# A change to a kernel

A Trainium2 kernel in raw Bass. Each change is traced through the code before it is run; then its result is given, and at the end why.

## The inputs

From the reference program:

~~~python
D_MODEL = 1024
BATCH = 1
SEQ = 256
DEPTH = 2
GRID_W = 64
CTX_LEN = 256
N_MIXERS = 2
N_ATTN_LAYERS = (DEPTH + 1) // 2
N_POOL_LAYERS = DEPTH // 2
N_MOD = 6
N_HEADS = 8
HEAD_DIM = 64
V_DIM = 2 * HEAD_DIM
ROPE_THETA = 10000.0
Q_BLOCK = 128
POOL_WINDOWS = (2, 4, 8, 16)
N_POOL_GROUPS = 4
POOL_GROUP_DIM = D_MODEL // N_POOL_GROUPS
N_EXPERTS = 32
N_EXPERT_GROUPS = 4
EXPERTS_PER_GROUP = N_EXPERTS // N_EXPERT_GROUPS
TOP_K = 2
D_EXPERT = D_MODEL // 2
MOE_BLOCK = 256
NORM_EPS = 1e-6
kernel_name = 'hybrid_diffattn_pool_moe_dit'
_drawn_inputs = setup_inputs
def setup_inputs(seed: int = 0) -> dict:
    key = jax.random.key(seed)
    ks = jax.random.split(key, 26)
    f32 = jnp.float32
    D = D_MODEL
    G = POOL_GROUP_DIM
    def nrm(k, shape, scale):
        return jax.random.normal(k, shape, f32) * scale
    return {
        'x': nrm(ks[0], (BATCH, SEQ, D), 1.0),
        'c': nrm(ks[1], (BATCH, D), 1.0),
        'ctx': nrm(ks[2], (BATCH, CTX_LEN, D), 1.0),
        'c_ctx': nrm(ks[3], (D,), 1.0),
        'ada_w': nrm(ks[4], (DEPTH, D, N_MOD * D), 0.5 * D ** -0.5),
        'ada_b': nrm(ks[5], (DEPTH, N_MOD * D), 0.01),
        'norm1_g': 1.0 + nrm(ks[6], (DEPTH, D), 0.05),
        'norm2_g': 1.0 + nrm(ks[7], (DEPTH, D), 0.05),
        'attn_w_in': nrm(ks[8], (N_ATTN_LAYERS, D, 3 * D), D ** -0.5),
        'attn_w_out': nrm(ks[9], (N_ATTN_LAYERS, N_HEADS * V_DIM, D), (N_HEADS * V_DIM) ** -0.5),
        'attn_q_gain': 1.0 + nrm(ks[10], (N_ATTN_LAYERS, HEAD_DIM), 0.05),
        'attn_k_gain': 1.0 + nrm(ks[11], (N_ATTN_LAYERS, HEAD_DIM), 0.05),
        'attn_lq1': nrm(ks[12], (N_ATTN_LAYERS, HEAD_DIM), 0.1),
        'attn_lk1': nrm(ks[13], (N_ATTN_LAYERS, HEAD_DIM), 0.1),
        'attn_lq2': nrm(ks[14], (N_ATTN_LAYERS, HEAD_DIM), 0.1),
        'attn_lk2': nrm(ks[15], (N_ATTN_LAYERS, HEAD_DIM), 0.1),
        'attn_sub_gain': 1.0 + nrm(ks[16], (N_ATTN_LAYERS, V_DIM), 0.05),
        'pool_w_in': nrm(ks[17], (N_POOL_LAYERS, D, D), D ** -0.5),
        'pool_w_group': nrm(ks[18], (N_POOL_LAYERS, N_POOL_GROUPS, G, G), G ** -0.5),
        'pool_scale': 1.0 + nrm(ks[19], (N_POOL_LAYERS, D), 0.1),
        'pool_w_out': nrm(ks[20], (N_POOL_LAYERS, D, D), D ** -0.5),
        'router_w': nrm(ks[21], (D, N_EXPERTS), D ** -0.5),
        'router_b': nrm(ks[22], (N_EXPERTS,), 0.01),
        'moe_w_gate': nrm(ks[23], (DEPTH, N_EXPERTS, D, D_EXPERT), D ** -0.5),
        'moe_w_up': nrm(ks[24], (DEPTH, N_EXPERTS, D, D_EXPERT), D ** -0.5),
        'moe_w_down': nrm(ks[25], (DEPTH, N_EXPERTS, D_EXPERT, D), D_EXPERT ** -0.5),
    }
def setup_inputs(seed=0):
    import zlib
    import numpy as np
    out = dict(_drawn_inputs(seed))
    spreads = {}
    factors = {'attn_q_gain': 5.665, 'attn_lq2': 8.0, 'router_b': 3.139}
    for name, (base, spread) in spreads.items():
        noise = np.random.default_rng([zlib.crc32(name.encode()), seed]).standard_normal(out[name].shape)
        drawn = base * np.exp(spread * noise) if base else spread * noise
        out[name] = jnp.asarray(drawn.astype(out[name].dtype))
    for name, factor in factors.items():
        out[name] = (out[name] * factor).astype(out[name].dtype)
    return out
~~~

## The kernel

This version passes the check below. Parts that the changes do not touch are left out, as marked.

~~~python
import math
from contextlib import ExitStack
import numpy as np
import concourse.bass as bass
from concourse import mybir
F32 = mybir.dt.float32
BF16 = mybir.dt.bfloat16
F32R = mybir.dt.float32r
I32 = mybir.dt.int32
ALU = mybir.AluOpType
ACT = mybir.ActivationFunctionType
AX = mybir.AxisListType.X
P = 128
D = 1024
KC = D // P
SEQ = 256
NT = SEQ // P
# ... lines 18 to 21 left out
NE, NG, PER_G = 32, 4, 8
FF = 512
SLOTS = 64
OVER = (2 * SEQ) // (SLOTS + 1)
PAIR = 2 * SLOTS
BODY = 6
TURNS = NE // BODY
# ... lines 29 to 50 left out
LATE = (8, 11)
TURN = {i: n for n, i in enumerate((0, 1, 2, 3, 4, 5, 6, 7, 9, 10, 8, 11))}
# ... lines 53 to 68 left out
    half = HD // 2
# ... lines 70 to 79 left out
def program(nc, x_d, ctx_d, ada_w, ada_b, w_in, w_out, pool_in, pool_grp, pool_out, router_w,
            w_gate, w_up, w_down, vec_d, row_d, const_d, rope_d, inv_n_d, out_d):
    stack = ExitStack()
    with stack:
# ... lines 84 to 90 left out
                nc.sbuf_tensor("LO", [P, 2048], F32R) as LO, nc.sbuf_tensor("AFTER_LO", [P, 1536], F32), \
                nc.sbuf_tensor("PICK", [P, 512], F32R) as PICK:
            pass
        KQH = sb("KQH", 10240)
        KT = KQH[:, 0:4096]
        QT = KQH[:, 4096:6144]
        HT = KQH[:, 6144:10240]
        TMP = sb("TMP", 2048)
# ... lines 99 to 106 left out
        PS = stack.enter_context(nc.psum_tensor("PS", [P, 8, 512], F32))
        def bank(i, n=1):
            return PS[:, i, :] if n == 1 else PS[:, i:i + n, :].rearrange("p b n -> p (b n)")
# ... lines 110 to 119 left out
        acc_of = {3: ring[:, work + 6144:work + 7168], 5: ring[:, work + 3072:work + 4096], 7: ring[:, work + 5120:work + 6144]}
# ... lines 121 to 133 left out
        probs = ring[:, work + 1024:work + 3072].rearrange("p (b m n) -> p b m n", b=2, m=2)
        wmix = ring[:, work + 3072:work + 4096].rearrange("p (b n) -> p b n", b=2)
        wT = ring[:, work + 4096:work + 5120].rearrange("p (b c n) -> p b c n", b=2, c=4)
        o_sb = ring[:, work + 5120:work + 6144].rearrange("p (b n) -> p b n", b=8)
        ctx_sb = TMP[:, :].rearrange("p (t d) -> p t d", t=NT)
# ... lines 139 to 145 stand in the diff
        slot = [ring[:, 12288 * i:12288 * (i + 1)] for i in range(3)]
        gu_w = [s[:, 0:8192].rearrange("p (a k f) -> p a k f", k=KC, a=2) for s in slot]
        dn_w = [s[:, 8192:12288].rearrange("p (c n) -> p c n", c=4) for s in slot]
        dn_rows = [s[:, 8192:12288].rearrange("p (a b n) -> p a b n", a=2, b=2) for s in slot]
        xd0 = 2048
        dense = KQH[:, xd0:xd0 + 4096].rearrange("p (k n) -> p k n", k=KC)
        xhi = HI[:, :].rearrange("p (t d) -> p t d", t=NT)
        xlo = LO[:, :].rearrange("p (t d) -> p t d", t=NT)
        xw = [KT[:, 512 * b:512 * b + 512].rearrange("p (k n) -> p k n", k=KC) for b in range(2)]
        res_t = QT[:, 0:512]
        rw = rope_g[:, 0:256].rearrange("p (k e) -> p k e", k=KC)
        part_lg = QT[:, 1792:2048]
        rbias2 = rope_g[:, 256:288]
        x_cols = [x_sb[:, t, :].rearrange("p (q k) -> p k q", k=KC) for t in range(NT)]
        sg = HT[:, 2048:2304].rearrange("p (t n) -> p t n", t=NT)
        t_sb = HT[:, 2560:3072]
        silu_sb = HT[:, 3072:3328]
        h_sb = HT[:, 3328:3584]
# ... lines 164 to 167 left out
        y_sb = TMP[:, 0:1024]
        route = sb("route", 20)
        pos, gate, pcur, dpos, dpos2 = (route[:, 4 * i:4 * i + 4] for i in range(5))
        first_slot = HT[:, 2304:2304 + NE + 8].bitcast(I32)
        mhalf = sb("mhalf", 16)
        def rt(i, n=64):
            return TMP[:, 64 * i:64 * i + n]
        def t2(ap):
            return ap.rearrange("p (t e) -> p t e", t=NT)
        acc_of |= {8: QT[:, 512:1536], 11: TMP[:, 1024:2048]}
        late_w = {n: ap.rearrange("p (k n) -> p k n", k=4) for n, ap in (((8, 0), slot[1][:, 0:4096]), ((8, 1), KT),
                                                                      ((11, 0), slot[0][:, 8192:12288]), ((11, 1), slot[0][:, 8192:12288]))}
        pool_w = slot[2][:, 0:8192].rearrange("p (k n) -> p k n", k=KC)
        grp_w = slot[2][:, 8192:10240].rearrange("p (g i n) -> p g i n", g=4, i=2)
        pout_w = slot[0][:, 0:8192].rearrange("p (k n) -> p k n", k=KC)
        dT = KQH[:, 2064:4112].rearrange("p (b t) -> p b t", b=8)
        y1T = HT[:, 2048:4096].rearrange("p (b t) -> p b t", b=8)
        up = QT[:, 16:16 + 2 * UP].rearrange("p (i t) -> p i t", i=2)
        pool_sum = [TMP[:, 1024:1024 + 2 * UP].rearrange("p (i t) -> p i t", i=2),
                    QT[:, 16 + 2 * UP:16 + 4 * UP].rearrange("p (i t) -> p i t", i=2)]
        root_diag = QT[:, 1104:1104 + SEQ]
        root_row = QT[:, 1360:1360 + SEQ]
        shift_u = QT[:, 1616:1616 + KC]
        squares_out = HT[:, 2048:3072]
        inv_n = TMP[:, 0:1024].rearrange("p (g t) -> p g t", g=4)
# ... lines 193 to 199 left out
            return stat[:, 50 + 10 * b + i:50 + 10 * b + i + n]
        def inv_z(u, m, n=1):
            return stat[:, 2 * (u % 4) + m:2 * (u % 4) + m + n]
        oss, oms = stat[:, 18:34], stat[:, 34:50]
        def col(l, what):
# ... lines 205 to 211 stand in the diff
        def fin_bank(i):
            return 0
        def bias_col(i):
            l, p = divmod(i, 6)
            c = V_ADA + 8 * (4 * l + COL_PARTS.index(p))
            return vec[:, c:c + 8]
        const_in, rows_in, vec_in, x_in, ctx_in = (sem(n) for n in ("const_in", "rows_in", "vec_in", "x_in", "ctx_in"))
        rw_in, bias0_in, bias1_in = sem("rw_in"), sem("bias0_in"), sem("bias1_in")
# ... lines 220 to 225 left out
        mod_mm, mod_raw, mod_fin, mod_used, ada_acc = (sem(n) for n in ("mod_mm", "mod_raw", "mod_fin", "mod_used", "ada_acc"))
# ... lines 227 to 238 left out
        class Layer:
            def __init__(self, l):
                self.l = l
                self.gu_in = [sem(f"gu_in{l}_{i}") for i in range(3)]
                self.gu2_in = [sem(f"gu2_in{l}_{i}") for i in range(3)]
                self.gu_half = sem(f"gu_half{l}")
                self.dn_in = [sem(f"dn_in{l}_{i}") for i in range(3)]
                (self.slots_known, self.picked, self.chosen, self.sg_ready, self.xg_done, self.xs_v, self.xs_a, self.xw_ready, self.gu_done,
                 self.silu_done, self.h_ready, self.tr_done, self.t_ready, self.dn_done, self.y_v, self.acc_done) = (
                    sem(f"{n}{l}") for n in ("slots_known", "picked", "chosen", "sg_ready", "xg_done", "xs_v", "xs_a", "xw_ready", "gu_done",
                                             "silu_done", "h_ready", "tr_done", "t_ready", "dn_done", "y_v", "acc_done"))
                self.ov_in, self.ov_pe, self.ov_act, self.ov_dve, self.ov_xw, self.ov_acc = (sem(f"ov_{n}{l}") for n in ("in", "pe", "act", "dve", "xw", "acc"))
            def slot(self, e):
                return (e + self.l) % 3
# ... lines 253 to 256 left out
        def _(sp):
            def rows_of(w, c0, n):
                return w.rearrange("(k p) n -> p k n", p=P)[:, :, c0:c0 + n]
            def load_expert(L, e, s, freed=False):
                for part in range(2):
                    if freed:
                        sp.wait_ge((L.gu_half, L.gu_done)[part], e - 2)
                    for a, w in enumerate((w_gate, w_up)):
                        sp.dma_start(gu_w[s][:, a, 4 * part:4 * part + 4, :],
                                     w[L.l, e].rearrange("(p k) f -> p k f", p=P)[:, 4 * part:4 * part + 4, :]
                                     ).then_inc((L.gu_in, L.gu2_in)[part][s], 16)
                if freed:
                    sp.wait_ge(L.dn_done, e - 2)
                sp.dma_start(dn_rows[s], w_down[L.l, e].rearrange("(a p b) n -> p a b n", a=2, b=2)).then_inc(L.dn_in[s], 16)
            sp.dma_start(vec[:, :], vec_d).then_inc(vec_in, 16)
            sp.dma_start(x_sb, x_d[0].rearrange("(t p) d -> p t d", p=P)).then_inc(x_in, 16)
            def load_columns(i, half, u):
                sp.dma_start(unit(u)[:, :, 512 * half:512 * half + 512],
                             rows_of(ada_w[i // 6], D * (i % 6) + 512 * half, 512)).then_inc(unit_in[u][half], 16)
# ... lines 276 to 284 left out
            for part in range(2):
                for i in range(2):
                    load_columns(i, part, i)
                sp.dma_start(unit(2)[:, 4 * part:4 * part + 4, :],
                             w_in[0, 512 * part:512 * part + 512, D:2 * D].rearrange("(k p) n -> p k n", p=P)).then_inc(unit_in[2][part], 16)
# ... lines 290 to 296 left out
            sp.dma_start(unit(0), rows_of(w_in[0], 0, D)).then_inc(w_in_s["q"], 16)
            sp.wait_ge(ada_acc, 4)
            sp.dma_start(unit(1), rows_of(w_in[0], 2 * D, D)).then_inc(w_in_s["v"], 16)
# ... lines 300 to 312 left out
            sp.dma_start(unit(2), rows_of(w_out[0], 0, D)).then_inc(w_in_s["o"], 16)
# ... lines 314 to 320 left out
            sp.wait_ge(mod_used, 10)
# ... lines 322 to 325 left out
            for L in layers:
# ... lines 327 to 331 left out
                if L.l == 0:
                    sp.wait_ge(L.gu_done, 30)
                    sp.wait_ge(L.dn_done, 30)
                    sp.dma_start(pool_w, rows_of(pool_in[0], 0, D)).then_inc(pin_in, 16)
                    sp.dma_start(grp_w, pool_grp[0].rearrange("g (i p) n -> p g i n", p=P)).then_inc(pin_in, 16)
                    sp.wait_ge(L.gu_done, 31)
                    sp.wait_ge(L.dn_done, 31)
                    sp.dma_start(pout_w, rows_of(pool_out[0], 0, D)).then_inc(pout_in, 16)
                sp.wait_ge(L.gu_done, NE)
                sp.wait_ge(L.dn_done, NE)
                sp.wait_ge(routed, L.l + 1)
                n_ov = sp.value_load(ov_info[0:1, OVER:OVER + 1], min_val=0, max_val=OVER)
                with sp.If(n_ov > 0):
                    with sp.Fori(0, OVER) as i:
                        with sp.If(i < n_ov):
                            sp.wait_ge(L.dn_done, NE + i)
                            e = sp.value_load(ov_info[0:1, bass.ds(i, 1)], min_val=0, max_val=NE - 1)
                            s = ov_slot[L.l]
                            sp.dma_start(gu_w[s][:, 0], w_gate[L.l, bass.ds(e, 1)].rearrange("o (p k) f -> p (o k) f", p=P)).then_inc(L.ov_in, 16)
                            sp.dma_start(gu_w[s][:, 1], w_up[L.l, bass.ds(e, 1)].rearrange("o (p k) f -> p (o k) f", p=P)).then_inc(L.ov_in, 16)
                            sp.dma_start(dn_rows[s], w_down[L.l, bass.ds(e, 1)].rearrange("o (a p b) n -> p (o a) b n", a=2, b=2)).then_inc(L.ov_in, 16)
                    sp.wait_ge(L.ov_acc, 1)
                if L.l == 0:
                    L1 = layers[1]
                    sp.wait_ge(L.acc_done, 4)
                    sp.dma_start(TMP[:, 0:1024], inv_n_d[0].partition_broadcast(P)).then_inc(invn_in, 16)
                    load_late(11, 0)
                    load_expert(L1, 0, L1.slot(0))
# ... lines 360 to 362 left out
                    load_expert(L1, 1, L1.slot(1))
                    sp.wait_ge(po_done, 4)
                    sp.wait_ge(ada_acc, 16)
                    load_expert(L1, 2, L1.slot(2))
        @block.gpsimd
        def _(pool):
# ... lines 369 to 373 left out
            inverse_root(0, ms0[:, 0:2])
            inverse_root(1, ms0[:, 2:4])
            for n in range(6):
                inverse_root(2 + n, msk)
            for g in range(4):
# ... lines 379 to 402 stand in the diff
                    pool.wait_ge(L.gu_done, NE)
                    with pool.Fori(0, OVER) as i:
                        with pool.If(i < n_ov):
                            pool.wait_ge(L.dn_done, NE + i)
                            window(i + NE, 0).then_inc(L.ov_xw, 1)
# ... lines 408 to 416 left out
        def _(pe):
            mm, tr = nc.tensor.matmul, nc.tensor.transpose
            def ada_mm(i, u):
                if i == 0:
                    pe.wait_ge(silu_c, 1)
                else:
                    pe.wait_ge(mod_used, TURN[i])
                for half in range(2):
                    pe.wait_ge(unit_in[u][half], 16 * UNIT_LOADS[u].index(i) + 16)
                    for c in range(2):
                        for j in range(4):
                            k = 2 * j + c
                            ins = mm(PS[32 * j:32 * j + 32, half, :], ccols[:, 32 * k:32 * k + 32],
# ... lines 430 to 451 left out
            def fin_start(i):
                pe.wait_ge(ada_acc, 14 + 2 * LATE.index(i) if i in LATE else 2 * (i - 1))
                pe.wait_ge(mod_used, TURN[i])
# ... lines 455 to 468 left out
            def first_blocks(half):
                for i in range(2):
                    if half:
                        pe.wait_ge(mod_used, 1)
# ... lines 473 to 543 left out
            def scores(u):
# ... lines 545 to 547 left out
                elif u == 7:
                    pe.wait_ge(mod_used, 10)
# ... lines 550 to 649 left out
            def route_products(L):
# ... lines 651 to 669 left out
                mm(PS[:, 3, 0:32], ones, chosen[:, 1, :], start=False, stop=True).then_inc(rt_cnt, 1)
                mm(PS[:, 2, 0:32], ones, chosen[:, 1, :], start=True, stop=False)
                mm(PS[:, 2, 0:32], tri, chosen[:, 0, :], start=False, stop=True)
                mm(PS[:, 2, 32:64], tri, chosen[:, 1, :], start=True, stop=True).then_inc(rt_cnt, 1)
                stay_busy(2, 7)
            def add_zero(last):
                z = ccols[:, :].bitcast(BF16)
                for b in range(4):
                    ins = mm(bank(b), z[:, 0:128], z[:, :], start=not last, stop=last, skip_group_check=True)
                return ins
            def gather_high(half, k, t):
                part = xhi[:, t, P * k:P * k + P]
                mm(gather_bank(half, k), part, picked[:, t, :], start=t == 0, stop=False)
            def gather_low(half, k, t):
                part = xlo[:, t, P * k:P * k + P]
                return mm(gather_bank(half, k), part, picked[:, t, :], start=False, stop=t == NT - 1)
            def gate_up(s, xs, ks):
                for k in ks:
                    for f in range(2):
                        ins = mm(PS[64 * f:64 * f + 64, 4, :], xs[:, k, 0:SLOTS],
                                 gu_w[s][:, :, k, 256 * f:256 * f + 256], start=k == 0, stop=k == KC - 1)
                return ins
            def transposes(s2):
                if s2 is not None:
                    for t in range(NT):
                        tr(PS[:, 5, P * t:P * t + P], s2[:, t, :], ident)
                for c in range(2):
                    ins = tr(PS[:, 5, 256 + P * c:256 + P * c + P], h_sb[:, P * c:P * c + P], ident)
                return ins
            def down(s):
                for c in range(4):
                    a, b = divmod(c, 2)
                    lhs = t_sb[:, 256 + P * b + 64 * a:256 + P * b + 64 * a + 64]
                    for f in range(2):
# ... lines 704 to 717 stand in the diff
                        mm(bank(2 * t + f), t_sb[:, P * t:P * t + P], y_sb[:, 512 * f:512 * f + 512], start=False, stop=False,
                           skip_group_check=True)
            def experts(L):
                pe.wait_ge(L.picked, 1)
                pe.wait_ge(lo_ready, 2 * L.l + 1)
                for k in range(4):
                    gather_high(0, k, 0)
                    gather_low(0, k, 0)
                pe.wait_ge(L.picked, 2)
                pe.wait_ge(xn_ready, 2 * L.l + 2)
                for k in range(4):
                    gather_high(0, k, 1)
                pe.wait_ge(lo_ready, 2 * L.l + 2)
                for k in range(KC):
                    if k >= 4:
                        pe.wait_ge((L.xs_v, L.xs_a)[k % 2], (k - 4) // 2 + 1)
                        gather_high(0, k, 0)
                        gather_low(0, k, 0)
                        gather_high(0, k, 1)
                    gather_low(0, k, 1).then_inc(L.xg_done, 1)
                pe.wait_ge(L.gu_in[L.slot(0)], 32)
                pe.wait_ge(L.xs_v, 4)
                pe.wait_ge(L.xs_a, 4)
                gate_up(L.slot(0), dense, range(4)).then_inc(L.gu_half, 1)
# ... lines 742 to 795 stand in the diff
                    with pe.Fori(0, OVER) as i:
                        with pe.If(i < n_ov):
                            pe.wait_ge(L.ov_xw, i + 1)
                            pe.wait_ge(L.ov_in, 48 * i + 48)
                            gate_up(s, xw[0], range(KC)).then_inc(L.ov_pe, 1)
                            pe.wait_ge(L.ov_dve, 6 * i + 4)
                            transposes(sg).then_inc(L.ov_pe, 1)
                            pe.wait_ge(L.ov_act, 2 * i + 2)
                            down(s).then_inc(L.dn_done, 1)
# ... lines 805 to 812 left out
            for n, b in enumerate(POOL_ORDER):
                if n >= 4:
                    pe.wait_ge(up_raw, n - 3)
                for k in range(KC):
                    if n == 0:
                        pe.wait_ge((h2_v, h2_a)[k % 2], k // 2 + 1)
                    ins = mm(PS[:, n % 4, 0:SEQ + 1], pool_w[:, k, P * b:P * b + P], xa[:, k, :],
                             start=k == 0, stop=k == KC - 1)
                ins.then_inc(u_done, 1)
                if n == 0:
                    for t in range(NT):
                        pe.wait_ge(root_ready, t + 1)
                        ins = mm(PS[:, 4, P * t:P * t + P], ones, root_diag[:, P * t:P * t + P], start=True, stop=True)
# ... lines 826 to 850 left out
        def _(act):
# ... lines 852 to 854 left out
            act.dma_start(rows, row_d[0].partition_broadcast(P)).then_inc(rows_in, 16)
# ... lines 856 to 865 left out
            def first_copies(half):
                for i in range(2):
# ... lines 868 to 870 left out
                    nc.scalar.copy(modraw[:, 512 * i:512 * i + 512], bank(i)).then_inc(mod_raw, 1)
# ... lines 872 to 876 left out
            def mod_copy(i):
                n = PE_BLOCKS.index(i)
                if i >= 1:
                    act.wait_ge(mod_fin, TURN[i])
                for half in range(2):
                    act.wait_ge(mod_mm, 2 * n + half + 1)
                    nc.scalar.copy(modraw[:, 512 * half:512 * half + 512], bank(half)).then_inc(mod_raw, 1)
            first_copies(1)
            act.wait_ge(mod_used, 2)
# ... lines 886 to 890 left out
            for g, p in ((0, 2), (1, 5)):
                act.dma_start(gate_row[g], ada_b[0, D * p:D * (p + 1)].partition_broadcast(P)).then_inc(bias0_in, 16)
            def kq_copy(m):
                act.wait_ge(kq_tr, m + 1)
                src = bank(2, 2).rearrange("p (h t) -> p h t", h=HEADS)
                if m < 4:
                    ins = nc.scalar.copy(kT[:, :, P * m:P * m + P], src)
                else:
                    ins = nc.scalar.copy(qT[:, :, P * (m - 4):P * (m - 4) + P], src)
                ins.then_inc(kq_in, 1)
            def exponentials(u):
# ... lines 902 to 905 left out
                for m in range(2):
                    ins = A(probs[:, b, m, :], bank(score_bank(u) + m), ACT.Exp, bias=ust(b, 2 + m),
                            scale=SCALE, accum_out=ust(b, 4 + m))
                ins.then_inc(exp_done, 1)
            def outputs(g):
                act.wait_ge(o_tr, g + 1)
                A(oT[:, 4 * (g % 2):4 * (g % 2) + 4, P * (g // 2):P * (g // 2) + P],
                  bank((2, 2, 0, 1)[g]).rearrange("p (j n) -> p j n", j=4), ACT.Identity,
                  scale=vec[:, V_SUB:V_SUB + 1]).then_inc(oT_ready, 1)
            for n in range(10):
# ... lines 916 to 918 left out
                src = bank(4 + 2 * (n % 2), 2)
                if n >= 6:
                    nc.scalar.copy(vals[:, n - 6, :], src).then_inc(proj_used, 1)
                else:
                    if n >= 1:
                        act.wait_ge(qn_ready, n)
                    nc.scalar.copy(raw, src).then_inc(proj_used, 1)
                    act.wait_ge(proj_used, n + 1)
                    nc.scalar.square(sq, raw).then_inc(sq_ready, 1)
# ... lines 928 to 935 stand in the diff
            exponentials(1)
            def output_copy(u):
                act.wait_ge(pv_done, u + 1)
                if u == 0:
                    act.wait_ge(mod_fin, TURN[7] + 1)
# ... lines 941 to 947 left out
            for u in range(16):
# ... lines 949 to 951 left out
                nc.scalar.copy(wT[:, u % 2].rearrange("p c n -> p (c n)"), bank(2)).then_inc(wT_ready, 1)
# ... lines 953 to 963 left out
            act.wait_ge(mod_used, 10)
            def square_tokens(n, t):
# ... lines 966 to 968 left out
                A(squares_out if n == 1 else bank(2 * t, 2), x_sb[:, t, :], ACT.Square, accum_out=ssn[:, t:t + 1]).then_inc(ssn_ready, 1)
            def norm_part():
                for k in range(1, KC, 2):
                    act.wait_ge(nt_tr, k + 1)
                    A(xa[:, k, 0:SEQ], PS[:, 4 + k % 4, 0:256], ACT.Identity, scale=col(1, 0)[:, k:k + 1]).then_inc(h2_a, 1)
# ... lines 974 to 976 left out
            def route_part(L):
# ... lines 978 to 983 left out
                for b in range(3):
                    t, q = divmod(b, 2)
                    act.wait_ge(xr_tr, 4 * L.l + b + 1)
                    nc.scalar.copy(h2T[:, 4 * q:4 * q + 4, P * t:P * t + P], PS[:, 4 + b, :].rearrange("p (k n) -> p k n", k=4)).then_inc(xr_a, 1)
                square_tokens(n, 1)
                act.wait_ge(rt_mm, 2 * L.l + 1)
                nc.scalar.copy(part_lg, PS[:, 0, 0:256]).then_inc(rt_sb, 1)
# ... lines 991 to 993 left out
            def spread(L, half, k):
                act.wait_ge(L.xg_done, KC * half + k + 1)
                A(dense[:, k, HALF * half:HALF * half + HALF], gather_bank(half, k), ACT.Identity,
                  bias=col(L.l, 3)[:, k:k + 1], scale=col(L.l, 2)[:, k:k + 1]).then_inc(L.xs_a, 1)
            def experts(L):
                for k in range(1, KC, 2):
                    spread(L, 0, k)
                act.wait_ge(L.gu_done, 1)
                A(silu_sb, PS[:, 4, 0:256], ACT.Silu).then_inc(L.silu_done, 1)
# ... lines 1003 to 1015 stand in the diff
                    if not last:
                        act.wait_ge(L.gu_done, e + 2)
# ... lines 1018 to 1023 stand in the diff
                step(BODY * TURNS + 1, 1, last=True)
                act.wait_ge(routed, L.l + 1)
                n_ov = act.value_load(ov_info[0:1, OVER:OVER + 1], min_val=0, max_val=OVER)
                with act.If(n_ov > 0):
                    with act.Fori(0, OVER) as i:
                        with act.If(i < n_ov):
                            act.wait_ge(L.ov_pe, 2 * i + 1)
                            A(silu_sb, PS[:, 4, 0:256], ACT.Silu).then_inc(L.ov_act, 1)
                            act.wait_ge(L.ov_pe, 2 * i + 2)
                            nc.scalar.copy(t_sb, bank(5)).then_inc(L.ov_act, 1)
                    act.wait_ge(L.ov_acc, 1)
            route_part(layers[0])
# ... lines 1036 to 1042 stand in the diff
                A(u, u, ACT.Identity, bias=shift_u[:, n:n + 1]).then_inc(up_ready, 1)
            for n, q in enumerate(POOL_ORDER):
                act.wait_ge(y1_done, n + 1)
                A(y1T[:, q, :], PS[:, 4 + n % 4, 0:256], ACT.Identity, scale=vec[:, V_PS + q:V_PS + q + 1]).then_inc(y1_ready, 1)
            route_part(layers[1])
# ... lines 1048 to 1054 left out
        def _(dve):
# ... lines 1056 to 1067 left out
            def first_norm(a, src, dst):
                dve.wait_ge(ss_ready, 2 * a + 2)
                V.tensor_scalar(ms0[:, 2 * a:2 * a + 2], ss0[:, 2 * a:2 * a + 2], 1.0 / D, EPS, ALU.mult, ALU.add).then_inc(ms_ready, 1)
# ... lines 1071 to 1094 left out
            def mod_use(i):
                l, p = divmod(i, 6)
                dve.wait_ge(mod_fin, TURN[i] + 1)
                if i:
                    dve.wait_ge(mod_used, TURN[i])
                if p not in COL_PARTS:
                    g = gate_row[2 * l + (p == 5)]
                    if l:
                        V.tensor_copy(g, bank(fin_bank(i), 2)).then_inc(mod_used, 1)
                    else:
                        dve.wait_ge(bias0_in, 32)
                        V.tensor_tensor(g, bank(fin_bank(i), 2), g, ALU.add).then_inc(mod_used, 1)
                    return
                parts = bank(0, 2).rearrange("p (k j m) -> p k j m", k=KC, j=4)
                who = 2 if i < 2 else 1
                if i in PE_BLOCKS:
                    for m in range(who):
                        ins = V.reduce_sum(nt_tmp[:, 8 * m:8 * m + 8], parts[:, :, :, m], AX)
                    link(ins)
                else:
                    link(V.reduce_sum(nt_tmp[:, 0:8], bank(0, 2).rearrange("p (k n) -> p k n", k=KC), AX))
                q = COL_PARTS.index(p)
                for m in range(who):
                    to = col(2 if m else l, (1, 0, 3, 2)[q])
                    s = nt_tmp[:, 8 * m:8 * m + 8]
                    if q % 2 == 0:
                        ins = V.tensor_tensor(to, s, bias_col(i), ALU.add)
                    else:
                        ins = V.tensor_tensor(nt_tmp[:, 16 + 8 * m:24 + 8 * m], s, bias_col(i), ALU.add)
                if q % 2:
                    link(ins)
                    v0 = (V_N1 if q == 1 else V_N2) + 8 * l
                    for m in range(who):
                        to = col(2 if m else l, (1, 0, 3, 2)[q])
                        ins = V.scalar_tensor_tensor(to, nt_tmp[:, 16 + 8 * m:24 + 8 * m], 1.0, vec[:, v0:v0 + 8], ALU.add, ALU.mult)
                ins.then_inc(mod_used, 1)
            def accumulate_late(i, part, weights):
                n = 2 * LATE.index(i) + part
                dve.wait_ge(late_in[part], 16 * LATE.index(i) + 16)
                for k in range(4):
                    c = weights[:, 4 * part + k:4 * part + k + 1]
                    if part == 0 and k == 0:
                        ins = V.tensor_scalar(acc_of[i], late_w[i, part][:, k, :], c, None, ALU.mult)
                    else:
                        ins = V.scalar_tensor_tensor(acc_of[i], late_w[i, part][:, k, :], c, acc_of[i], ALU.mult, ALU.add)
                    if k < 3 or part:
                        link(ins)
# ... lines 1142 to 1148 stand in the diff
                acc = acc_of.get(i, modraw)
                if i == 3:
                    dve.wait_ge(h_x, 2 * KC)
                elif i == 7:
                    dve.wait_ge(kq_tr, 6)
                elif i >= 3:
                    dve.wait_ge(mod_fin, i if acc_of.get(i - 1, modraw) is acc else i - 1)
# ... lines 1156 to 1168 left out
            def first_use(half):
                dve.wait_ge(mod_fin, half + 1)
                ks = slice(4 * half, 4 * half + 4)
                for i in range(2):
                    parts = bank(i).rearrange("p (k j m) -> p k j m", k=4, j=4)
# ... lines 1174 to 1183 left out
                ins.then_inc(mod_used, 1)
                dve.wait_ge(mod_used, half + 1)
# ... lines 1186 to 1268 left out
            def router_columns(L, b):
                dve.wait_ge(rb_mm, L.l + 1)
                V.tensor_tensor(rbias2, PS[:, b, 0:32], rbias[:, :], ALU.add)
                V.tensor_tensor(rw, rw, col(L.l, 2).unsqueeze(2).broadcast_to([P, KC, NE]), ALU.mult).then_inc(rw_ready, 1)
# ... lines 1273 to 1302 left out
            def add_experts(L):
                for n, q in enumerate((0, 2, 1, 3)):
                    dve.wait_ge(L.acc_done, n + 1)
                    xs = x_sb[:, q // 2, 512 * (q % 2):512 * (q % 2) + 512]
                    V.tensor_tensor(xs, xs, bank(q), ALU.add).then_inc(x_upd, 1)
# ... lines 1308 to 1318 left out
            def mean_square(n, t):
                dve.wait_ge(ssn_ready, 2 * n + t + 1)
                V.tensor_scalar(msn[:, t:t + 1], ssn[:, t:t + 1], 1.0 / D, EPS, ALU.mult, ALU.add).then_inc(ms_ready, 1)
# ... lines 1322 to 1325 left out
            def norm_part():
                for k in range(0, KC, 2):
                    dve.wait_ge(nt_tr, k + 1)
                    V.tensor_scalar(xa[:, k, 0:SEQ], PS[:, 4 + k % 4, 0:256], col(1, 0)[:, k:k + 1], None, ALU.mult).then_inc(h2_v, 1)
# ... lines 1330 to 1334 left out
            def scaled_inputs(n):
# ... lines 1336 to 1340 left out
                V.tensor_copy(shift_u[:, n:n + 1], PS[:, n % 4, SEQ:SEQ + 1]).then_inc(up_raw, 1)
# ... lines 1342 to 1422 left out
            def positions(L):
                pd, late, tile_e, cnt = t2(rt(9)), rt(12, 64)[:, 32:64], rt(7, 8), rt(6)[:, 0:32]
# ... lines 1425 to 1430 left out
                V.tensor_copy(first_slot[:, 0:NE], dstart).then_inc(L.slots_known, 1)
# ... lines 1432 to 1473 left out
            def choose(n, g, done, count, ready):
# ... lines 1475 to 1479 left out
                ins.then_inc(done, 1)
                dve.wait_ge(done, count)
                V.tensor_tensor(g, part[0][:, :, 0:n], part[1][:, :, 0:n], ALU.add).then_inc(ready, 1)
            def spread_v(L, half, k):
                dve.wait_ge(L.xg_done, KC * half + k + 1)
                V.tensor_scalar(dense[:, k, HALF * half:HALF * half + HALF], gather_bank(half, k),
                                col(L.l, 2)[:, k:k + 1], col(L.l, 3)[:, k:k + 1], ALU.mult, ALU.add).then_inc(L.xs_v, 1)
            def gated_outputs(L, second, f):
                g = gate_row[2 * L.l + 1]
                return V.tensor_tensor(y_sb[64 * second:64 * second + 64, 512 * f:512 * f + 512], PS[64 * f:64 * f + 64, 6, :],
                                       g[64 * f:64 * f + 64, 512 * f:512 * f + 512], ALU.mult)
            def experts(L):
# ... lines 1492 to 1494 left out
                for k in range(0, KC, 2):
                    spread_v(L, 0, k)
                dve.wait_ge(L.xg_done, KC)
                pick(L, dpos2)
                positions(L)
                choose(PAIR, sg, L.chosen, 1, L.sg_ready)
                overflow_tiles(L)
                def hidden(n):
                    dve.wait_ge(L.silu_done, n)
                    V.tensor_tensor(h_pairs, silu_sb.rearrange("p (q b) -> p q b", b=2),
# ... lines 1505 to 1519 stand in the diff
                        dve.wait_ge(L.tr_done, e + 1)
                        choose(PAIR, sg, L.chosen, 2 * g + 3, L.sg_ready)
                    dve.wait_ge(L.dn_done, e + 1)
                    for f in range(2):
# ... lines 1524 to 1533 stand in the diff
                n_ov = dve.value_load(ov_info[0:1, OVER:OVER + 1], min_val=0, max_val=OVER)
                with dve.If(n_ov > 0):
                    with dve.Fori(0, OVER) as i:
                        with dve.If(i < n_ov):
                            V.tensor_scalar(pcur, pcur, -float(SLOTS), None, ALU.add).then_inc(L.ov_dve, 1)
                            dve.wait_ge(L.ov_dve, 6 * i + 1)
                            choose(SLOTS, sg[:, :, 0:SLOTS], L.ov_dve, 6 * i + 2, L.ov_dve)
# ... lines 1541 to 1543 left out
                            dve.wait_ge(L.dn_done, NE + i + 1)
# ... lines 1545 to 1552 left out
            V.tensor_copy(xa[:, :, SEQ], col(1, 1))
# ... lines 1554 to 1557 left out
            for turn in range(4):
# ... lines 1559 to 1574 left out
                V.tensor_tensor(dT[:, 2 * g:2 * g + 2, :], mean, up[:, :, PAD:PAD + SEQ], ALU.subtract).then_inc(d_ready, 1)
# ... lines 1576 to 1606 left out
~~~

## The check

Each version is built for the chip and then run in the instruction-level simulator with its race detector on. The run must end, and the outputs must be finite and agree with the reference within bounds. A version can fail by a data race, a semaphore race, a deadlock, NaN or inf, wrong values, a read of memory that it has not written, or a refusal by the build. The simulator fills memory that was never written with NaN and refuses most reads of bytes that still belong to an earlier tile.

## Change 1, to the kernel above

~~~diff
--- before.py
+++ after.py
@@ -139,7 +139,8 @@
         hT = HT[:, :].rearrange("p (k t) -> p k t", k=KC)
         oT = HT[:, 2048:4096].rearrange("p (h t) -> p h t", h=HEADS)
         h2T = HT[:, 2048:4096].rearrange("p (k t) -> p k t", k=KC)
-        gate_row = [TMP[:, 0:1024], TMP[:, 1024:2048], HT[:, 0:1024], HT[:, 1024:2048]]
+        gate_row = [TMP[:, 0:1024], TMP[:, 1024:2048], HT[:, 0:1024], TMP[:, 1024:2048]]
+        late_bias = [HT[:, 0:1024], HT[:, 1024:2048]]
         kT = KT[:, :].rearrange("p (h t) -> p h t", h=HEADS)
         qT = QT[:, :].rearrange("p (h t) -> p h t", h=HEADS)
         xa = KQH[:, 0:KC * (SEQ + 1)].rearrange("p (k n) -> p k n", k=KC)
@@ -205,7 +206,7 @@
             c = 32 * l + 8 * what
             return cols[:, c:c + 8]
         def gather_bank(half, k):
-            b = (6, 7, 3, 2)[k % 4] if half else 4 + k % 4
+            b = (6, 7, 3, 2, 7, 3, 2, 6)[k] if half else 4 + k % 4
             return PS[:, b, 0:HALF]
         def score_bank(u):
             return 4 + 2 * (u % 2) if u < 7 else (6, 0, 4)[u % 3]
@@ -379,24 +380,29 @@
                 inverse_root(8 + g, oms[:, 4 * g:4 * g + 4])
             def windows(L):
                 def first_of(e):
-                    return pool.value_load(first_slot[0:1, e:e + 1] if isinstance(e, int) else first_slot[0:1, bass.ds(e, 1)],
-                                           min_val=0, max_val=2 * SEQ)
+                    if isinstance(e, int):
+                        return pool.value_load(first_slot[0:1, e:e + 1], min_val=0, max_val=SLOTS * e)
+                    return pool.value_load(first_slot[0:1, bass.ds(e, 1)], min_val=0, max_val=2 * SEQ)
                 def copy_window(slot0, b):
                     return nc.gpsimd.tensor_copy(xw[b], KQH[:, bass.ds(slot0 + xd0, 4096)].rearrange("p (k n) -> p k n", k=KC)[:, :, 0:SLOTS])
                 def window(e, b):
                     return copy_window(first_of(e), b)
                 pool.wait_ge(L.slots_known, 1)
-                firsts = [first_of(e) for e in (1, 2)]
+                firsts = [first_of(e) for e in (1, 2, 3)]
+                pool.wait_ge(L.xs_v, 4)
+                pool.wait_ge(L.xs_a, 4)
+                for e, slot0 in zip((1, 2, 3), firsts):
+                    if e == 1:
+                        pool.wait_ge(L.xg_done, 2 * KC - 4)
+                    if e == 3:
+                        pool.wait_ge(L.gu_done, 2)
+                    copy_window(slot0, e % 2).then_inc(L.xw_ready, 1)
                 pool.wait_ge(L.xs_v, 9)
                 pool.wait_ge(L.xs_a, 8)
-                for e, slot0 in zip((1, 2), firsts):
-                    copy_window(slot0, e % 2).then_inc(L.xw_ready, 1)
-                with pool.Fori(0, (NE - 3) // 2) as it:
+                with pool.Fori(0, (NE - 4) // 2) as it:
                     for c in range(2):
-                        pool.wait_ge(L.gu_done, 2 * it + (2 + c))
-                        window(2 * it + (3 + c), (3 + c) % 2).then_inc(L.xw_ready, 1)
-                pool.wait_ge(L.gu_done, NE - 2)
-                window(NE - 1, (NE - 1) % 2).then_inc(L.xw_ready, 1)
+                        pool.wait_ge(L.gu_done, 2 * it + (3 + c))
+                        window(2 * it + (4 + c), c).then_inc(L.xw_ready, 1)
                 pool.wait_ge(routed, L.l + 1)
                 n_ov = pool.value_load(ov_info[0:1, OVER:OVER + 1], min_val=0, max_val=OVER)
                 with pool.If(n_ov > 0):
@@ -704,14 +710,42 @@
                         ins = mm(PS[64 * f:64 * f + 64, 6, :], lhs, dn_w[s][:, c, 512 * f:512 * f + 512],
                                  start=c == 0, stop=c == 3)
                 return ins
-            def combine(L, y, done=None):
-                for f in range(2):
-                    pe.wait_ge(L.y_v, y + f + 1)
-                    for t in range(NT):
-                        ins = mm(bank(2 * t + f), t_sb[:, P * t:P * t + P], y_sb[:, 512 * f:512 * f + 512], start=False,
-                                 stop=done is not None, skip_group_check=True)
-                        if done is not None:
-                            ins.then_inc(done, 1)
+            def combine(L, y, f, done=None):
+                pe.wait_ge(L.y_v, y + f + 1)
+                for t in range(NT):
+                    ins = mm(bank(2 * t + f), t_sb[:, P * t:P * t + P], y_sb[:, 512 * f:512 * f + 512], start=False,
+                             stop=done is not None, skip_group_check=True)
+                    if done is not None:
+                        ins.then_inc(done, 1)
+            def second_places(L, k):
+                for t in range(NT):
+                    gather_high(1, k, t)
+                    ins = gather_low(1, k, t)
+                ins.then_inc(L.xg_done, 1)
+            def turn_hidden(L, e, c, it):
+                pe.wait_ge(L.h_ready, e + 1)
+                if c % 2:
+                    pe.wait_ge(L.sg_ready, 3 * it + (c // 2 + 1))
+                transposes(sg if c % 2 else None).then_inc(L.tr_done, 1)
+            def gate_up_first(L, e, c, it):
+                pe.wait_ge(L.gu_in[L.slot(c)], (2 * it + c // 3) * 32 + 32)
+                pe.wait_ge(L.xw_ready, e)
+                gate_up(L.slot(c), xw[c % 2], range(4)).then_inc(L.gu_half, 1)
+            def gate_up_second(L, e, c, it):
+                pe.wait_ge(L.gu2_in[L.slot(c)], (2 * it + c // 3) * 32 + 32)
+                gate_up(L.slot(c), xw[c % 2], range(4, KC)).then_inc(L.gu_done, 1)
+            def down_product(L, e, c, it):
+                pe.wait_ge(L.t_ready, e + 1)
+                pe.wait_ge(L.dn_in[L.slot(c)], (2 * it + c // 3) * 16 + 16)
+                pe.wait_ge(L.y_v, 2 * e)
+                down(L.slot(c)).then_inc(L.dn_done, 1)
+            def sum_and_next(L, e, c, it):
+                combine(L, 2 * e, 0)
+                turn_hidden(L, e + 1, c + 1, it)
+                combine(L, 2 * e, 1)
+                down_product(L, e + 1, c + 1, it)
+                gate_up_first(L, e + 2, c + 2, it)
+                gate_up_second(L, e + 2, c + 2, it)
             def combine_overflow():
                 for t in range(NT):
                     for f in range(2):
@@ -742,54 +776,53 @@
                 pe.wait_ge(L.gu2_in[L.slot(0)], 32)
                 gate_up(L.slot(0), dense, range(4, KC)).then_inc(L.gu_done, 1)
                 pe.wait_ge(L.picked, 4)
-                for k in range(KC):
+                for k in range(4):
                     if k == 3:
                         pe.wait_ge(L.slots_known, 1)
-                    if k >= 4:
-                        pe.wait_ge((L.xs_v, L.xs_a)[k % 2], 4 + (k - 4) // 2 + 1)
-                    for t in range(NT):
-                        gather_high(1, k, t)
-                        ins = gather_low(1, k, t)
-                    ins.then_inc(L.xg_done, 1)
+                    second_places(L, k)
                 pe.wait_ge(L.h_ready, 1)
-                pe.wait_ge(L.sg_ready, 1)
-                transposes(sg).then_inc(L.tr_done, 1)
+                transposes(None).then_inc(L.tr_done, 1)
                 pe.wait_ge(L.t_ready, 1)
-                pe.wait_ge(L.xs_v, 7)
+                pe.wait_ge(L.xs_v, 5)
                 pe.wait_ge(L.dn_in[L.slot(0)], 16)
                 down(L.slot(0)).then_inc(L.dn_done, 1)
-                pe.wait_ge(L.gu_in[L.slot(1)], 32)
-                pe.wait_ge(L.xw_ready, 1)
-                gate_up(L.slot(1), xw[1], range(4)).then_inc(L.gu_half, 1)
-                pe.wait_ge(L.gu2_in[L.slot(1)], 32)
-                gate_up(L.slot(1), xw[1], range(4, KC)).then_inc(L.gu_done, 1)
+                gate_up_first(L, 1, 1, 0)
+                gate_up_second(L, 1, 1, 0)
+                pe.wait_ge(L.xs_a, 5)
+                second_places(L, 4)
+                pe.wait_ge(L.xs_v, 6)
+                second_places(L, 5)
+                pe.wait_ge(L.xs_a, 6)
+                second_places(L, 6)
+                pe.wait_ge(L.y_v, 2)
+                second_places(L, 7)
+                turn_hidden(L, 1, 1, 0)
                 pe.wait_ge(L.xs_a, 8)
+                down_product(L, 1, 1, 0)
+                pe.wait_ge(L.xs_v, 8)
                 pe.wait_ge(mod_used, TURN[LATE[L.l]] + 1)
                 add_zero(False)
-                def step(e, c, it, last=False):
-                    n = c + 1
-                    pe.wait_ge(L.h_ready, e + 1)
-                    if c % 2 == 0:
-                        pe.wait_ge(L.sg_ready, 3 * it + (c // 2 + 1))
-                    transposes(None if c % 2 else sg).then_inc(L.tr_done, 1)
-                    if not last:
-                        pe.wait_ge(L.gu_in[L.slot(n)], (2 * it + n // 3) * 32 + 32)
-                        pe.wait_ge(L.xw_ready, e + 1)
-                        gate_up(L.slot(n), xw[n % 2], range(4)).then_inc(L.gu_half, 1)
-                    pe.wait_ge(L.t_ready, e + 1)
-                    pe.wait_ge(L.dn_in[L.slot(c)], (2 * it + c // 3) * 16 + 16)
-                    if c % 2:
-                        pe.wait_ge(L.y_v, 2 * e)
-                    down(L.slot(c)).then_inc(L.dn_done, 1)
-                    if not last:
-                        pe.wait_ge(L.gu2_in[L.slot(n)], (2 * it + n // 3) * 32 + 32)
-                        gate_up(L.slot(n), xw[n % 2], range(4, KC)).then_inc(L.gu_done, 1)
-                    if c % 2:
-                        combine(L, 2 * e, L.acc_done if last else None)
-                with pe.Fori(0, TURNS) as it:
-                    for c in range(1, BODY + 1):
-                        step(BODY * it + c, c, it)
-                step(BODY * TURNS + 1, 1, TURNS, last=True)
+                gate_up_first(L, 2, 2, 0)
+                gate_up_second(L, 2, 2, 0)
+                sum_and_next(L, 1, 1, 0)
+                def pair(e, c, it, down_first=False):
+                    turn_hidden(L, e, c, it)
+                    if down_first:
+                        down_product(L, e, c, it)
+                    gate_up_first(L, e + 1, c + 1, it)
+                    if not down_first:
+                        down_product(L, e, c, it)
+                    gate_up_second(L, e + 1, c + 1, it)
+                    sum_and_next(L, e, c, it)
+                with pe.Fori(0, TURNS - 1) as it:
+                    for c in range(3, BODY + 3, 2):
+                        pair(BODY * it + c, c, it)
+                for c in (3, 5):
+                    pair(BODY * (TURNS - 1) + c, c, TURNS - 1, down_first=True)
+                turn_hidden(L, NE - 1, 1, TURNS)
+                down_product(L, NE - 1, 1, TURNS)
+                for f in range(2):
+                    combine(L, 2 * NE - 2, f, L.acc_done)
                 n_ov = pe.value_load(ov_info[0:1, OVER:OVER + 1], min_val=0, max_val=OVER)
                 s = ov_slot[L.l]
                 with pe.If(n_ov > 0):
@@ -928,8 +961,8 @@
                 if 2 <= n <= 7:
                     kq_copy(n - 2)
             def load_bias(g, p):
-                act.dma_start(gate_row[g][0:1, :], ada_b[1, D * p:D * (p + 1)].partition_broadcast(1)).then_inc(bias1_in, 16)
-            load_bias(2, 2)
+                act.dma_start(late_bias[g][0:1, :], ada_b[1, D * p:D * (p + 1)].partition_broadcast(1)).then_inc(bias1_in, 16)
+            load_bias(0, 2)
             def load_router():
                 act.dma_start(rw, router_w.rearrange("(p k) e -> p k e", p=P)).then_inc(rw_in, 16)
             load_router()
@@ -1003,13 +1036,11 @@
                 spread(L, 1, 1)
                 spread(L, 1, 3)
                 act.wait_ge(L.tr_done, 1)
-                nc.scalar.copy(t_sb, PS[:, 5, :]).then_inc(L.t_ready, 1)
-                for k in range(5, KC, 2):
-                    spread(L, 1, k)
+                nc.scalar.copy(t_sb[:, 256:512], PS[:, 5, 256:512]).then_inc(L.t_ready, 1)
                 def step(e, c, last=False, first=False):
                     if not first:
                         act.wait_ge(L.tr_done, e + 1)
-                        a = 256 * (c % 2)
+                        a = 256 * (1 - c % 2)
                         nc.scalar.copy(t_sb[:, a:512], PS[:, 5, a:512]).then_inc(L.t_ready, 1)
                     else:
                         act.wait_ge(routed, L.l + 1)
@@ -1018,6 +1049,8 @@
                         act.wait_ge(L.h_ready, e + 1)
                         A(silu_sb, PS[:, 4, 0:256], ACT.Silu).then_inc(L.silu_done, 1)
                 step(0, 0, first=True)
+                spread(L, 1, 5)
+                spread(L, 1, 7)
                 with act.Fori(0, TURNS) as it:
                     for c in range(1, BODY + 1):
                         step(BODY * it + c, c)
@@ -1036,7 +1069,7 @@
             experts(layers[0])
             norm_part()
             load_router()
-            load_bias(3, 5)
+            load_bias(1, 5)
             for n, b in enumerate(POOL_ORDER):
                 act.wait_ge(up_raw, n + 1)
                 u = up[:, n % 2, PAD:PAD + SEQ]
@@ -1142,7 +1175,7 @@
                 if part:
                     late = LATE.index(i)
                     dve.wait_ge(bias1_in, 16 * late + 16)
-                    ins = V.tensor_tensor(acc_of[i][0:1, :], acc_of[i][0:1, :], gate_row[2 + late][0:1, :], ALU.add)
+                    ins = V.tensor_tensor(acc_of[i][0:1, :], acc_of[i][0:1, :], late_bias[late][0:1, :], ALU.add)
                 ins.then_inc(ada_acc, 1)
                 dve.wait_ge(ada_acc, 13 + n)
             def accumulate(i, u):
@@ -1505,15 +1538,11 @@
                                     PS[:, 4, 256:512].rearrange("p (q b) -> p q b", b=2), ALU.mult).then_inc(L.h_ready, 1)
                 spread_v(L, 1, 0)
                 hidden(1)
-                for k in range(2, KC, 2):
-                    spread_v(L, 1, k)
+                spread_v(L, 1, 2)
                 overflow_slots(L)
-                dve.wait_ge(L.xg_done, 2 * KC)
-                V.memset(HT[:, 0:SLOTS], 0.0).then_inc(L.xs_v, 1)
-                dve.wait_ge(L.xs_v, 9)
                 mod_use(LATE[L.l])
                 def step(e, c, it, last=False):
-                    if c % 2 == 0 and not isinstance(it, int):
+                    if c % 2 and not last:
                         V.tensor_scalar(pcur, pcur, -float(PAIR), None, ALU.add).then_inc(L.chosen, 1)
                         g = 3 * it + c // 2
                         dve.wait_ge(L.chosen, 2 * g + 2)
@@ -1524,10 +1553,15 @@
                         gated_outputs(L, c % 2, f).then_inc(L.y_v, 1)
                     if not last:
                         hidden(e + 2)
+                step(0, 0, 0)
+                for k in range(4, KC, 2):
+                    spread_v(L, 1, k)
+                dve.wait_ge(L.xg_done, 2 * KC)
+                V.memset(HT[:, 0:SLOTS], 0.0).then_inc(L.xs_v, 1)
+                dve.wait_ge(L.xs_v, 9)
                 with dve.Fori(0, TURNS) as it:
-                    for c in range(BODY):
+                    for c in range(1, BODY + 1):
                         step(BODY * it + c, c, it)
-                step(BODY * TURNS, 0, TURNS)
                 step(BODY * TURNS + 1, 1, TURNS, last=True)
                 link(V.tensor_scalar(pcur, pos, -float(NE * SLOTS - SLOTS), None, ALU.add))
                 link(V.memset(sg[:, :, SLOTS:PAIR], 0.0))
~~~

### Trace

1. Hunks in order.
- `gate_row[3]` moves from `HT[:, 1024:2048]` to `TMP[:, 1024:2048]`. `late_bias` names `HT[:, 0:1024]` and `HT[:, 1024:2048]`.
- `gather_bank` for half 1 gives banks 6,7,3,2,7,3,2,6.
- Pool windows 1 to 3 are static with `max_val=SLOTS * e` and start before `xs_v` 9. The loop then runs e = 4 to 31.
- PE `combine` is split by f. Helpers, a new prologue and a pairwise loop replace `step`.
- ACT bias loads use `late_bias`. The first copy covers t_sb columns 256:512, the full-copy parity flips, and `spread(L,1,5)` and `spread(L,1,7)` come after `step(0, 0, first=True)`.
- DVE: the late bias add is renamed. `mod_use(LATE[L.l])` now precedes the memset of `HT[:, 0:SLOTS]`. `step(0,0,0)` runs before spreads 4 and 6, and the choosing of a pair moves to odd c.

2. Bias names. `load_bias(0, 2)` writes HT[0:1, 0:1024], and the add for i=8 reads `late_bias[0]` after `bias1_in` 16. `load_bias(1, 5)` writes HT[0:1, 1024:2048], and i=11 reads `late_bias[1]` after 32. These are the same bytes as before, now under the new name.

3. PSUM banks for half 1. k=4 uses bank 7, last held by k=1, an ACT spread; `pe.wait_ge(L.xs_a, 5)` covers it. k=5 uses bank 3, held by k=2 on DVE, covered by `xs_v` 6. k=6 uses bank 2, held by k=3 on ACT, covered by `xs_a` 6. k=7 uses bank 6, held by down(0), covered by `y_v` 2. down(0) itself follows `xs_v` 5, the k=0 read of bank 6. down(1) follows `xs_a` 8, which is k=7's reader. `add_zero` on banks 0 to 3 comes after `xs_v` 8 and `xs_a` 8. No bank conflict is found here.

4. Early windows. Window 1 starts at slot 64 at most and ends at 128. Window 3 starts at 192 at most and ends at 256. With halves of HALF columns in a 512-wide row, they stay in half 0, done at `xs_v` 4 and `xs_a` 4. Highest address for e=3: 2048+192+7*512+64 = 5888, below HT at 6144. Where `picked` lies is left out; the wait for `xg_done` 12 stands before the first copy. e=3 reuses xw[1] after `gu_done` 2, and e=4 reuses xw[0] after 3. The loop has 14 trips: the last is it=13, e=30 and 31, waiting for 29 and 30. Total `xw_ready` is 31.

5. Deadlock question in the prologue. PE `second_places(L, 7)` waits for `y_v` 2. DVE makes these in `step(0,0,0)` after `dn_done` 1, which PE issues earlier and which needs `t_ready` 1 and `xs_v` 5, both available. DVE `hidden(2)` needs `silu_done` 2. ACT gives it after `gu_done` 2, which PE reaches from `xw_ready` 1, and that needs `xg_done` 12, met by k=0 to 3. ACT then spreads 5 and 7 as `xg_done` reaches 14 and 16. DVE spreads 4 and 6, then memsets. `xs_v` becomes 4+4+1 = 9. PE's wait for `mod_used` is met, since DVE's mod_use depends on `mod_fin`; the producing PE lines are left out but precede this code as before. No cycle appears.

6. Loop counts. First pair: e=3, c=3, it=0; `sg_ready` 2. Middle: it=2, c=7, e=19; `sg_ready` 3*2+4 = 10; DVE step c=5 at it=2 has g=8 and makes the tenth. Last: e=31, c=1, it=5; `sg_ready` 16, against one initial plus 15 from five trips. `chosen` goes 1, then 2 and 3 at g=0, up to 30 and 31 at g=14. Weight waits for c=9, it=0 give 3*32+32, the fourth load of that slot, right for e=9. The final `down_first` pairs reach gate_up for 31. The counts agree.

7. t_sb and y_sb. Odd c transposes sg and h, and ACT copies from a=0; even c copies 256:512. `combine(L, 2*e, 1)` reads t_sb 0:256 while ACT may write 256:512, which is disjoint. The next full copy follows a `tr_done` issued after both combines. DVE rewrites y_sb for e+1 only after that `dn_done`, also issued after both. For experts 1 to 31, bank 4 is refilled only after PE has waited for `h_ready` of its last user. This part holds.

8. DVE order around the memset, layer 0. `mod_use(8)`: l=1, p=2, so `g = gate_row[2]`, that is HT[:, 0:1024], written by `V.tensor_copy(g, bank(fin_bank(i), 2))`. Later the DVE runs `V.memset(HT[:, 0:SLOTS], 0.0)`. Before the change the memset came first and the copy overwrote it. Now columns 0 to 63 of layer 1's mixer gate are zero. The consumer of `gate_row[2]` is left out, but the pool mixer runs after `experts(layers[0])`, and no printed line rewrites those columns. The pool branch would then be missing from 64 of 1024 columns: wrong, finite values.

9. Are copy and memset ordered? DVE waits for `xg_done` 16, PE raised that after `y_v` 2, and DVE made those after the copy on its in-order queue. So this pair is ordered; only the value suffers.

10. The same move in layer 1. `mod_use(11)`: p=5, so `g = gate_row[3]`, TMP[:, 1024:2048]. The copy ends in `.then_inc(mod_used, 1)` and mod_use has no wait after it. Next is `step(0, 0, 0)`. With c=0 the branch `if c % 2 and not last` is skipped, so `chosen`, `tr_done` and choose's waits all disappear. What remains is `dve.wait_ge(L.dn_done, e + 1)` with value 1, then `gated_outputs(L, 0, f)`, which reads `gate_row[2 * L.l + 1]`, the very bytes just written.

11. Does `dn_done` 1 imply the copy has finished? PE's down(0) waits for `t_ready` 1, `xs_v` 5 and `dn_in`. Its inputs are `h_ready` 1 and spread 0, all issued on DVE before mod_use. PE waits for `mod_used` only before `add_zero`, after down(1). So `dn_done` can stand at 1 before the copy completes. Formerly step(0) raised and awaited `chosen` from an instruction behind the copy, which closed this. The Trainium skill's VectorE page says that the drain does not make a same-engine read after write safe without a semaphore. The kernel's `link` and self-waits treat it so throughout. This read is an unordered data race, in layer 1 only; layer 0 reads `gate_row[1]`, written long before.

12. Weighing. Two faults: the unordered read of `gate_row[3]` in layer 1's first step, and the zeroed gate columns from layer 0. The second is certain in value but is seen only when outputs are compared. The first should stop the run earlier under the race detector, provided it tracks same-engine hazards. The forecast is a data race, with wrong values behind it.

Verdict before the run: it fails with a data race (chance of passing: 5 in 100).

### Result

The version failed with a data race.

~~~text
RaceCondition: Single-core race (core 0)
WRITE(KQH) without proper synchronization with prior op READ(LO) which is PE instruction #696, but this WRITE is only synchronized with PE instructions through #694.
Prior Instruction I-1706 :  PE Matmult out=[dt.float32@PS_set+1024:[[4096, 128], [1, 256]]] in=[dt.float32r@PICK_set:[[512, 128], [1, 256]], dt.float32r@LO_set+384:[[2048, 128], [1, 128]]] start_tensor_calc=False stop_tensor_calc=False tile_size=(128, 128) tile_position=(0, 0) 
Current Instruction I-4795 : DVE TensorCopy wait:S[mod_used]>=10 out=[dt.float32@KQH_set+6144:[[10240, 128], [1, 1024]]] in=[dt.float32@PS_set:[[4096, 128], [1, 1024]]]  update:S[mod_used]++1
~~~

## Trying a fix

The message sets a DVE write of `KQH` columns 6144 to 7167 against PE #696, a read of `LO` from 384. The write is `mod_use(8)`: `TURN[8]` is 10 and `gate_row[2]` is `HT[:, 0:1024]`. The read is `gather_low(1, 3, 0)`, with 128*3 = 384 and bank 2 at 1024. `LO` therefore shares these bytes. DVE is ordered only through spread k=2, which waited for `xg_done` 11; the change put `mod_use(LATE[L.l])` before `xg_done` 16. A repair must put layer 0's copy behind that wait and, by step 8, behind the memset. Layer 1's copy goes to `TMP` and feeds `step(0, 0, 0)`, so it stays early; steps 10 and 11 ask for a wait on `mod_used` there. Splitting the call by layer serves both and needs no new memory.

~~~diff
--- before.py
+++ after.py
@@ -1541,5 +1541,7 @@
                 spread_v(L, 1, 2)
                 overflow_slots(L)
-                mod_use(LATE[L.l])
+                if L.l:
+                    mod_use(LATE[L.l])
+                    dve.wait_ge(mod_used, TURN[LATE[L.l]] + 1)
                 def step(e, c, it, last=False):
                     if c % 2 and not last:
@@ -1560,4 +1562,6 @@
                 V.memset(HT[:, 0:SLOTS], 0.0).then_inc(L.xs_v, 1)
                 dve.wait_ge(L.xs_v, 9)
+                if not L.l:
+                    mod_use(LATE[L.l])
                 with dve.Fori(0, TURNS) as it:
                     for c in range(1, BODY + 1):
~~~

Layer 0's copy now follows every gather that reads `LO` and the completed memset; layer 1's first gated product waits for `mod_used` 12. No cycle arises: PE raises `xg_done` 16 before it waits for `mod_used` 11, and `gu_done` 3 still follows that wait, so window 4 stays ordered after the copy. The main risk is a second race once hidden: the early windows write `KT` while gathers 4 to 7 run, and the place of `HI` is left out. Chance of passing: 72 in 100.

The patched version read memory that it had not written, or went out of bounds.

~~~text
RuntimeError: Attempt to read data for sbuf tensor HI (id: 8) accessed memory that's potentially conflicting with
  - KQH (line 85, 
~~~

### A second try, on top of the first

The reported race is gone; a refused read it hid now shows. Cut after `line 85, `, the message says a read of `HI` conflicts with `KQH`. Pool's window 1 writes `xw[1]`, `KT[:, 512:1024]`, after `xg_done` 12, which covers only k=0 to 3 of half 1. Gathers 4 to 7 still read `xhi`; with `xd0` at 2048, `HI` likely fills `KQH` columns 0 to 2047, so window 1 replaces their t=0 columns. Before the change the windows waited for `xs_v` 9, behind `xg_done` 16. Window 1 must wait for `xg_done` 16; alone that deadlocks, because PE waits for `xw_ready` 1 before `second_places(L, 4)`. Expert 1's gate and up products must therefore follow `second_places(L, 7)`. Moving `xw[1]` within `KT` would lean on the exact place of `HI`.

~~~diff
--- before.py
+++ after.py
@@ -394,5 +394,5 @@
                 for e, slot0 in zip((1, 2, 3), firsts):
                     if e == 1:
-                        pool.wait_ge(L.xg_done, 2 * KC - 4)
+                        pool.wait_ge(L.xg_done, 2 * KC)
                     if e == 3:
                         pool.wait_ge(L.gu_done, 2)
@@ -787,6 +787,4 @@
                 pe.wait_ge(L.dn_in[L.slot(0)], 16)
                 down(L.slot(0)).then_inc(L.dn_done, 1)
-                gate_up_first(L, 1, 1, 0)
-                gate_up_second(L, 1, 1, 0)
                 pe.wait_ge(L.xs_a, 5)
                 second_places(L, 4)
@@ -797,4 +795,6 @@
                 pe.wait_ge(L.y_v, 2)
                 second_places(L, 7)
+                gate_up_first(L, 1, 1, 0)
+                gate_up_second(L, 1, 1, 0)
                 turn_hidden(L, 1, 1, 0)
                 pe.wait_ge(L.xs_a, 8)
~~~

All gathers end before any window writes `KT`, and windows 1 to 3 still precede the half-1 memset. Gathers 4 to 6 need only spreads 0 to 3, and gather 7 needs `y_v` 2 from `dn_done` 1; none needs `gu_done` 2, so `xg_done` 16, `xw_ready` 1, `gu_done` 2 and `hidden(2)` follow without a cycle. Counts stay. Bank 4 is still refilled after `h_ready` 1. A further hazard in layer 1 or the left-out lines remains the risk. Chance of passing: 82 in 100.

The patched version passed the check.

The pass confirms the tries together; no hunk was tested alone, and the patched version was not run on a chip. It cures both reported faults. It gives up expert 1's products running ahead of gathers 4 to 7. The place of `HI` was inferred, and the cut message does not name the write that replaced its bytes. "windows 1 to 3 still precede" is false: only window 1 must. "need only spreads 0 to 3" is false: `down(L.slot(0))` also stands before them.

## Why change 1 failed

The Trainium skill's overview page says that engines run in parallel and synchronize only through semaphores. A write over bytes that another engine still reads, under whatever tensor name, must be ordered after every such read, by a wait of its own or through a chain of waits. Before the change, DVE's wait for `2 * KC` protected `LO`, and the Pool windows' wait for the memset behind it protected `HI`. A chip could gather gate values or window columns in place of parts of x.

The trace in hindsight. The forecast was right, but by a wrong cause. Steps 10 and 11 decided it, with a DVE read of TMP in layer 1; the run stopped on PE's read of `LO` in layer 0.

Step 9 is false: "only the value suffers". The same copy is unordered with PE's gathers for k = 3 to 6. The gather for k = 7 waits for `y_v` 2, which the DVE raises behind the copy, so it would read `LO` after the copy has replaced it.

Step 12 is false: "The first should stop the run earlier". The run stopped in layer 0, at I-4795. Its count of two faults is false too: it misses the writes over `LO` and `HI`.

Step 4 checks the windows' source columns in `dense`, but not what their writes to `xw` replace. It left the wait for `xg_done` 12 unexamined, and the first try's run then stopped on a read of `HI`.

Step 8's zeroed columns follow from the printed order; the patched version copies after the memset. Steps 10 and 11's read is closed there by `dve.wait_ge(mod_used, TURN[LATE[L.l]] + 1)`. No run shows either fault. Step 8 left its consumer to omitted lines, and step 5 the PE lines behind `mod_fin`.

To carry over. When a write moves ahead of a semaphore wait, or its wait is replaced by an earlier one, list every access to its bytes that the old wait covered, including accesses to tensors under other names whose storage was released before the written buffer was allocated.
